# A change to a kernel

A Trainium2 kernel in Tile. Each change is traced through the code before it is run; then its result is given, and at the end why.

## The inputs

From the reference program:

~~~python
D_MODEL = 1024
BATCH = 1
SEQ = 256
DEPTH = 2
HEAD_DIM = 64
ATTN_SCALE = HEAD_DIM ** -0.5
ROPE_THETA = 10000.0
Q_BLOCK = 128
NEG_INF = -1e30
NORM_EPS = 1e-6
A_HEADS = D_MODEL // (4 * HEAD_DIM)
A_KV_HEADS = max(1, A_HEADS // 2)
A_WINDOW = 128
B_HEADS = D_MODEL // (4 * HEAD_DIM)
B_KV_HEADS = 1
CMP_STRIDE = 16
CMP_LEN = 2 * CMP_STRIDE
CMP_HIDDEN = 4 * HEAD_DIM
SLC_LEN = 64
SLC_TOPK = 16
NSA_WINDOW = 512
SLC_FORCED_SCORE = 1e9
C_HEAD_DIM = 128
C_HEADS = D_MODEL // (2 * C_HEAD_DIM)
CONV_WIDTH = 4
GDN_CHUNK = 64
D_FF_RAW = -(-8 * D_MODEL // 3)
D_FF = -(-D_FF_RAW // 256) * 256
A_Q = A_HEADS * HEAD_DIM
A_KV = A_KV_HEADS * HEAD_DIM
B_Q = B_HEADS * HEAD_DIM
B_KV = B_KV_HEADS * HEAD_DIM
B_GATES = 3 * B_HEADS
C_QK = C_HEADS * C_HEAD_DIM
MIX_WIDTH = A_Q + B_Q + C_QK
IN_SPLITS = (A_Q, A_KV, A_KV, B_Q, B_KV, B_KV, B_KV, B_KV, B_KV, B_KV, B_GATES, 3 * C_QK, C_QK, C_HEADS, C_HEADS)
IN_WIDTH = sum(IN_SPLITS)
DEPTH_2 = 1
N_MEM = 256
CHUNK = 128
def setup_inputs(seed=0):
    out = dict(first_inputs(seed))
    for name, value in second_inputs(seed + 1).items():
        if name != "x":
            out[name + "_2"] = value
    return out
def setup_inputs(seed=0):
    import zlib
    import numpy as np
    out = dict(_drawn_inputs(seed))
    spreads = {}
    factors = {'ada_b': 2.738,
     'attn_sinks': 8.0,
     'cmp_k_w1': 3.826,
     'cmp_k_w2': 3.483,
     'cmp_pe_k': 8.0,
     'cmp_pe_v': 4.766,
     'gdn_A_log': 3.168,
     'ffn1_norm_2': 5.863,
     'mix_norm_2': 2.848,
     'sgu_ln_g_2': 8.0,
     'sgu_ln_b_2': 8.0,
     'out_norm_a_2': 5.605,
     'out_norm_b_2': 5.472,
     'cross_norm_2': 8.0,
     'mem_norm_2': 8.0,
     'ffn2_norm_2': 8.0,
     'final_norm_2': 2.754}
    for name, (base, spread) in spreads.items():
        noise = np.random.default_rng([zlib.crc32(name.encode()), seed]).standard_normal(out[name].shape)
        drawn = base * np.exp(spread * noise) if base else spread * noise
        out[name] = jnp.asarray(drawn.astype(out[name].dtype))
    for name, factor in factors.items():
        out[name] = (out[name] * factor).astype(out[name].dtype)
    return out
~~~

## The kernel

This version passes the check below. Parts that the changes do not touch are left out, as marked.

~~~python
import math
from collections import OrderedDict
import numpy as np
import concourse.bass as bass
import concourse.tile as tile
from concourse import mybir
F32 = mybir.dt.float32
F32R = mybir.dt.float32r
I32 = mybir.dt.int32
AF = mybir.ActivationFunctionType
OP = mybir.AluOpType
AX = mybir.AxisListType
PSUM = bass.MemoryType.PSUM
D = 1024
S = 256
L = 2
FF = 2816
NF = FF // 128
EPS = 1e-6
LN_EPS = 1e-5
NEG = -1e30
CHUNK_COLS = 1104
A_HEAD_ORDER = (0, 2, 1, 3)
# ... lines 24 to 42 left out
WIN = _win_groups()
def _plan():
# ... lines 45 to 50 left out
        for g, cols in WIN.items():
# ... lines 52 to 79 left out
    out = OrderedDict()
    off = 0
    for k, spec in p.items():
        n = 1024 if spec is None or isinstance(spec, int) else sum(len(s[2]) * len(s[3]) for s in spec)
        out[k] = (off, n, spec)
        off += 128 * n
    return out, off
PLAN, WBIG = _plan()
def _pack_weights(inputs):
    big = np.empty(WBIG, np.float32)
    for k, (off, n, spec) in PLAN.items():
        dst = big[off:off + 128 * n].reshape(128, n)
        if isinstance(spec, int):
            dst[:] = inputs["ada_w"][k[1]][:, 128 * spec:128 * spec + 128].T
            continue
        if spec is None:
            _, l, j = k
            for half, name in enumerate(("cmp_k_w1", "cmp_v_w1")):
                w = inputs[name][l].reshape(32, 64, 256)[4 * j:4 * j + 4]
                dst[64 * half:64 * half + 64] = w.transpose(1, 0, 2).reshape(64, n)
            continue
        o = 0
        for name, l, kcs, cols in spec:
            w = inputs[name][l]
            c0, c1 = cols[0], cols[-1] + 1
            cs = slice(c0, c1) if cols == list(range(c0, c1)) else cols
            for kc in kcs:
                dst[:, o:o + len(cols)] = w[128 * kc:128 * kc + 128, cs]
                o += len(cols)
    return big
class _Cols:
    def __init__(self):
        self.at, self.n = {}, 0
    def add(self, name, n):
        self.at[name] = (self.n, n)
        self.n += n
COLS = _Cols()
for _l in range(L):
    for _n, _c in (("norm_mix", 8), ("norm_ffn", 8), ("ada_b", 48), ("conv", 48), ("gdn_norm", 1),
                   ("pe", 32), ("w2k", 256), ("w2v", 128)):
        COLS.add((_n, _l), _c)
for _n in ("ffn1_norm_2", "mix_norm_2", "out_norm", "cross_norm_2", "mem_norm_2", "ffn2_norm_2", "fin1", "fin2", "sgu_b"):
    COLS.add(_n, 8)
ROWS = _Cols()
for _l in range(L):
    for _n in ("sink", "A_log", "dt"):
        ROWS.add((_n, _l), 4)
ROWS_N = ROWS.n
CONST = _Cols()
for _n, _c in (("ident", 128), ("upper", 128), ("after", 128), ("one", 128), ("ropec", 128), ("ropes", 128),
               ("caus1", 256), ("band1", 256), ("cmpm", 32), ("cmpv", 32), ("sel", 32),
               ("lev", 128), ("levt", 7 * 128), ("dil1", 256), ("freq", 8)):
    CONST.add(_n, _c)
def _consts():
    out = np.zeros((128, CONST.n), np.float32)
    def put(name, a):
        o, n = CONST.at[name]
        out[:, o:o + n] = np.asarray(a, np.float32).reshape(128, n)
    p = np.arange(128)
    r, c = p[:, None], p[None, :]
    put("ident", r == c)
    put("upper", r <= c)
    put("after", r > c)
    put("one", np.ones((128, 128)))
    inv = (np.float32(1.0) / (np.float32(10000.0) ** (np.arange(0, 64, 2, dtype=np.float32) / np.float32(64)))).astype(np.float32)
    cc, ss = np.zeros((128, 2, 64)), np.zeros((128, 2, 64))
    for t in range(2):
        ang = ((t * 128 + p).astype(np.float32)[:, None] * inv[None, :]).astype(np.float32).astype(np.float64)
        cc[:, t] = np.concatenate([np.cos(ang), np.cos(ang)], 1)
        ss[:, t] = np.concatenate([-np.sin(ang), np.sin(ang)], 1)
    put("ropec", cc)
    put("ropes", ss)
    m = np.where(c <= r, 0.0, NEG)
    put("caus1", np.concatenate([np.zeros((128, 128)), m], 1))
# ... lines 154 to 165 left out
    for i in range(7):
        b = 1 << i
        off = (r // (2 * b) == c // (2 * b)) & (r // b % 2 == 0) & (c // b % 2 == 1)
        if i == 0:
            put("lev", -1.0 * off)
        levt[:, i] = -1.0 * off.T
    put("levt", levt)
    def dil(dist):
        n = ((dist >= 0) & (dist <= 128)).astype(int)
        n = n + ((dist >= 0) & (dist % 4 == 0)) + ((dist >= 0) & (dist % 16 == 0))
        return np.where(n > 0, np.log(np.maximum(n, 1)), NEG)
# ... lines 177 to 180 left out
def _pack(inputs):
    i = inputs
    cols = np.zeros((128, COLS.n), np.float32)
    def put(name, a):
        o, n = COLS.at[name]
        cols[:, o:o + n] = a.reshape(128, n)
# ... lines 187 to 222 left out
MARKS = None
def drain(a):
    for _ in a:
        pass
def merge(a, b):
    live = [a, b]
    while live:
        for g in list(live):
            if next(g, live) is live:
                live.remove(g)
class Net:
    def __init__(self, tc, ins, out):
        self.tc, self.nc, self.ins, self.out = tc, tc.nc, ins, out
        self.uid = 0
        self.pre = {}
    def xk(self, m):
        return self.x[:, m]
    def x2(self, b):
        return self.x[:, 2 * b:2 * b + 2].rearrange("p a t -> p (a t)")
    def name(self, n):
        self.uid += 1
        return f"{n}_{self.uid}"
    def halt(self, stop):
        self.n_done = getattr(self, "n_done", 0) + 1
        return self.n_done >= stop
    def mark(self, l):
        if MARKS is not None:
            MARKS.append((self.nc.next_id(), l))
    def bank(self, tag, bufs):
        return self.psum.tile([128, 512], F32, tag=self.name("pst"), name=self.name("ps" + tag))
    def ps(self):
        return self.bank("b", 4)
    def pi(self):
        return self.bank("i", 2)
    def pw(self):
        return self.bank("w", 2)
    def slot(self, n, width, dt, tag, bufs):
        nm = self.name(n)
        return self.work.tile([128, width], dt, tag=nm, name=nm)
    def g4(self, n="g4"):
        return self.slot(n, 1024, F32, "s4", self.n4)
    def g2(self, n="g2", dt=F32):
        return self.slot(n, 512, dt, "s2", self.n2)
    def c2(self, n="c2"):
        return self.slot(n, 512, F32, "c2", self.nc2)
    def g1(self, n="g1", dt=F32):
        nm = self.name(n)
        return self.common.tile([128, 256], dt, tag=nm, name=nm)
    def col(self, w, n="col", bufs=2):
        nm = self.name(n)
        return self.common.tile([128, w], F32, name=nm, tag=nm)
    def cc(self, name):
        o, n = CONST.at[name]
        return self.consts[:, o:o + n]
    def pc(self, name):
        o, n = COLS.at[name]
        return self.colt[:, o:o + n]
    def pr(self, name):
        o, n = ROWS.at[name]
        return self.rowt[:, o:o + n]
    def fetch(self, key, tag="raw", bufs=5):
        off, n, _ = PLAN[key]
        cols = CHUNK_COLS if tag == "raw" else 1024
        raw = self.raw.tile([128, cols], F32, tag=tag, name=self.name("raw"), bufs=bufs)
        w = self.ins["wbig"]
        self.nc.sync.dma_start(raw[:, :n], bass.AP(tensor=w.tensor, offset=w.offset + off, ap=[[n, 128], [1, n]]))
        return raw[:, :n]
    def ahead(self, keys):
        for k in keys:
            self.pre[k] = self.weight(k)
    def weight(self, key):
        if key in self.pre:
            return self.pre.pop(key)
        r = self.fetch(key)
        n = PLAN[key][1]
        hi = self.hl.tile([128, CHUNK_COLS], F32R, tag="hi", name=self.name("hi"))
        lo = self.hl.tile([128, CHUNK_COLS], F32R, tag="lo", name=self.name("lo"))
        self.nc.scalar.activation(hi[:, :n], r, AF.Copy)
        self.nc.vector.tensor_tensor(lo[:, :n], r, hi[:, :n].bitcast(F32), op=OP.subtract)
        return hi[:, :n], lo[:, :n]
    def mm(self, out, lhsT, rhs, start=True, stop=True):
        self.nc.tensor.matmul(out, lhsT, rhs, start=start, stop=stop)
    def mm3(self, out, l, r, start, stop):
        self.mm(out, l[0], r[0], start, False)
        self.mm(out, l[0], r[1], False, False)
        self.mm(out, l[1], r[0], False, stop)
    def tr(self, out, in_):
        self.nc.tensor.transpose(out, in_, self.cc("ident"))
    def b3(self, a, n):
        return a[:, None, :].to_broadcast([128, n, a.shape[1]])
    def bc(self, a, n):
        return a[:, :, None].to_broadcast([128, a.shape[1], n])
    def rstd(self, dst, src, n, scale, eps):
        self.nc.vector.tensor_scalar(dst, src, scale, eps, op0=OP.mult, op1=OP.add)
        self.nc.gpsimd.tensor_tensor(dst, dst, self.mhalf[:, :n], op=OP.pow)
    def row_rstd(self, halves, outs):
        n = len(halves)
        ss, r = self.col(2, "ss"), self.col(1, "rs")
        for i, (a, o) in enumerate(zip(halves, outs)):
            self.nc.scalar.activation(o, a, AF.Square, accum_out=ss[:, i:i + 1])
        if n == 2:
            self.nc.vector.tensor_tensor(ss[:, 0:1], ss[:, 0:1], ss[:, 1:2], op=OP.add)
        self.rstd(r, ss[:, 0:1], 1, 1.0 / (512 * n), EPS)
        return r
    def normed(self, halves, outs):
        r = self.row_rstd(halves, outs)
        for a, o in zip(halves, outs):
            self.nc.vector.tensor_scalar(o, a, r, None, op0=OP.mult)
    def split(self, src, hi, lo):
        self.nc.scalar.activation(hi, src, AF.Copy)
        self.nc.vector.tensor_tensor(lo, src, hi.bitcast(F32), op=OP.subtract)
    def to_hT(self, xn, scale, hi, lo, kcs):
        nc = self.nc
        banks = [self.ps() for _ in range(len(kcs) // 2)]
        for t in range(2):
            for i, kc in enumerate(kcs):
                o = (i % 2) * 256 + t * 128
                c = kc % 4 * 128
                self.tr(banks[i // 2][:, o:o + 128], xn[t][kc // 4][:, c:c + 128])
        for i, kc in enumerate(kcs):
            p, s = banks[i // 2][:, (i % 2) * 256:(i % 2) * 256 + 256], scale[:, kc:kc + 1]
            nc.scalar.activation(hi(kc), p, AF.Copy, scale=s)
            nc.vector.scalar_tensor_tensor(lo(kc), p, s, hi(kc).bitcast(F32), op0=OP.mult, op1=OP.subtract)
    def square(self, b, gain=None):
        sq = self.c2("sq2")
        if gain is None:
            self.nc.scalar.activation(sq, self.x2(b), AF.Square)
        else:
            for j in range(2):
                m = 2 * b + j
                self.nc.scalar.activation(sq[:, j * 256:j * 256 + 256], self.xk(m), AF.Square, scale=gain[:, m:m + 1])
        if b == 3:
            return [sq[:, :256], sq[:, 256:]]
        s = self.g1("sqs")
        self.nc.vector.tensor_tensor(s, sq[:, :256], sq[:, 256:], op=OP.add)
        return [s]
    def sums(self, sq):
        p = self.pi()
        for i, s in enumerate(sq):
            for t in range(2):
                self.mm(p[:, t:t + 1], s[:, t * 128:t * 128 + 128], self.cc("one")[:, 0:1], i == 0 and t == 0,
                        i == len(sq) - 1 and t == 1)
        return p[:, :2]
    def spread(self, r):
        p = self.pi()
        for t in range(2):
            self.mm(p[:, t * 128:t * 128 + 128], r[:, t:t + 1].to_broadcast([128, 128]), self.cc("ident"))
        return p[:, :256]
    def token_rstd(self, sq):
        r = self.col(2, "trs")
        self.rstd(r, self.sums(sq), 2, 1.0 / D, EPS)
        return r
    def norm_block(self, m, R, scale, shift, hi, lo):
        v, act = self.nc.vector, self.nc.scalar
        t = self.g1("hv")
        v.scalar_tensor_tensor(t, self.xk(m), scale[:, m:m + 1], R, op0=OP.mult, op1=OP.mult)
        if shift is None:
            self.split(t, hi(m), lo(m))
        else:
            b = shift[:, m:m + 1]
            act.activation(hi(m), t, AF.Identity, bias=b)
            v.scalar_tensor_tensor(lo(m), t, b, hi(m).bitcast(F32), op0=OP.add, op1=OP.subtract)
    def scaled(self, m, scale, hi, lo):
        s = scale[:, m:m + 1]
        self.nc.scalar.activation(hi(m), self.xk(m), AF.Copy, scale=s)
        self.nc.vector.scalar_tensor_tensor(lo(m), self.xk(m), s, hi(m).bitcast(F32), op0=OP.mult, op1=OP.subtract)
    def new_hT(self):
        t = [self.hpool.tile([128, 8, 256], F32R, tag=n, name=self.name(n)) for n in ("hhi", "hlo")]
        return [lambda kc, a=a: a[:, kc] for a in t]
    def pairs(self, n=4):
        t = [[self.common.tile([128, 512], F32R, tag="oT", name=self.name("oT"), bufs=8) for _ in range(2)] for _ in range(n)]
        return [lambda kc, w=w: t[kc // 2][w][:, (kc % 2) * 256:(kc % 2) * 256 + 256] for w in range(2)], t
    def norm_hT(self, sq, scale, shift=None, dst=None):
        self.mark("norm")
        hi, lo = dst or self.new_hT()
        R = self.spread(self.token_rstd(sq))
        for m in range(8):
            self.norm_block(m, R, scale, shift, hi, lo)
        return hi, lo
    def ws(self, keys, hT, turns=False):
        p = self.pw()
        n = len(keys)
        w = [[a.rearrange("p (k c) -> p k c", k=8) for a in self.weight(key)] for key in keys] if turns else None
        order = [(j, kc) for kc in range(8) for j in range(n)] if turns else [(j, kc) for j in range(n) for kc in range(8)]
        for j, kc in order:
            if not turns and kc == 0:
                w = {j: [a.rearrange("p (k c) -> p k c", k=8) for a in self.weight(keys[j])]}
            o = p[:, j * 256:j * 256 + 256]
            if turns:
                first, last = (j, kc) == order[0], (j, kc) == order[-1]
            else:
                first, last = kc == 0, kc == 7
            self.mm3(o, (w[j][0][:, kc], w[j][1][:, kc]), (hT[0](kc), hT[1](kc)), first, last)
        return p
    def tok(self, keys, hT, outs):
        n = 8 // len(keys)
        for i, key in enumerate(keys):
            wh, wl = (a.rearrange("p (k c) -> p k c", k=n) for a in self.weight(key))
            for t in range(2):
                ts = slice(t * 128, t * 128 + 128)
                for k in range(n):
                    kc = n * i + k
                    self.mm3(outs[t], (hT[0](kc)[:, ts], hT[1](kc)[:, ts]), (wh[:, k], wl[:, k]), kc == 0, kc == 7)
    def accs(self):
        return [self.ps() for _ in range(4)]
    def into(self, accs, m, l, w, first, last):
        o = accs[m // 2][:, (m % 2) * 256:(m % 2) * 256 + 256]
        ms = slice(m * 128, m * 128 + 128)
        self.mm3(o, (w[0][:, ms], w[1][:, ms]), l, first and m % 2 == 0, last and m % 2 == 1)
    def rows(self, accs, t, l, w, first, last):
        ts = slice(t * 128, t * 128 + 128)
        for h in range(2):
            hs = slice(h * 512, h * 512 + 512)
            self.mm3(accs[t][h], (l[0][:, ts], l[1][:, ts]), (w[0][:, hs], w[1][:, hs]), first, last)
    def project(self, name, l, oT, accs, after=(), late=2):
        key = lambda j: (name, l, j) if l is not None else (name, j)
        self.mark("proj")
        for j in range(8 - late):
# ... lines 441 to 443 left out
        ws = [self.weight(key(j)) for j in range(8 - late, 8)]
        self.ahead(after)
        for b in range(4):
            for i, w in enumerate(ws):
                j = 8 - late + i
                for m in (2 * b, 2 * b + 1):
                    self.into(accs, m, (oT[0](j), oT[1](j)), w, False, j == 7)
    def setup(self):
        nc, ins = self.nc, self.ins
        self.mark("pre")
        self.consts = self.fix.tile([128, CONST.n], F32, name="constt")
        self.colt = self.fix.tile([128, COLS.n], F32, name="colt")
        self.rowt = self.fix.tile([128, ROWS_N], F32, name="rowt")
        self.x = self.fix.tile([128, 8, S], F32, name="xres")
        self.mhalf = self.fix.tile([128, 8], F32, name="mhalf")
        self.crow = self.fix.tile([128, D], F32, name="crow")
        nc.scalar.dma_start(self.colt, ins["cols"])
        nc.scalar.dma_start(self.consts[:, :128], ins["consts"][:, :128])
        nc.vector.memset(self.mhalf, -0.5)
        r = ins["c"]
        nc.scalar.dma_start(self.crow, bass.AP(tensor=r.tensor, offset=r.offset, ap=[[0, 128], [1, D]]))
        nc.scalar.activation(self.crow, self.crow, AF.Silu)
        self.mod = {}
    def setup2(self):
        nc, ins = self.nc, self.ins
        nc.scalar.dma_start(self.consts[:, 128:], ins["consts"][:, 128:])
        r = ins["rows"]
        nc.scalar.dma_start(self.rowt, bass.AP(tensor=r.tensor, offset=r.offset, ap=[[0, 128], [1, ROWS_N]]))
    def ada(self, l, js):
        nc = self.nc
        self.mark("ada")
        if l not in self.mod:
            self.mod[l] = self.fix.tile([128, 48], F32, name=f"mod{l}")
        m = self.mod[l]
        for j in js:
            w = self.fetch(("ada", l, j), "side", 2)
            self.nc.vector.tensor_tensor_reduce(w, w, self.crow, 1.0, 0.0, OP.mult, OP.add, m[:, j:j + 1])
    def ada_bias(self, l, j0, j1):
        m = self.mod[l][:, j0:j1]
        self.nc.vector.tensor_tensor(m, m, self.pc(("ada_b", l))[:, j0:j1], op=OP.add)
    def mod_scale(self, l, norm, which):
        s = self.col(8, "msc")
        self.nc.vector.scalar_tensor_tensor(s, self.mod[l][:, 8 * which:8 * which + 8], 1.0, self.pc((norm, l)),
                                            op0=OP.add, op1=OP.mult)
        return s
    def residual(self, accs, gate=None, factor=None, scale=None, gain=None):
        v = self.nc.vector
        self.mark("resid")
        hT = self.new_hT() if scale is not None else None
        out, out2 = [], []
        for b in range(4):
            if gate is not None:
                for m in (2 * b, 2 * b + 1):
                    a = accs[b][:, (m % 2) * 256:(m % 2) * 256 + 256]
                    v.scalar_tensor_tensor(self.xk(m), a, gate[:, m:m + 1], self.xk(m), op0=OP.mult, op1=OP.add)
            elif factor is not None:
                v.scalar_tensor_tensor(self.x2(b), accs[b], factor, self.x2(b), op0=OP.mult, op1=OP.add)
            else:
                v.tensor_tensor(self.x2(b), accs[b], self.x2(b), op=OP.add)
            if scale is not None:
                for m in (2 * b, 2 * b + 1):
                    self.scaled(m, scale, *hT)
            else:
                out += self.square(b)
        if scale is not None:
            for b in range(4):
                out += self.square(b)
                if gain is not None:
                    out2 += self.square(b, gain)
        res = [out] + ([out2] if gain is not None else [])
        return (res, hT) if scale is not None else out
    def spread_sb(self, r):
        R = self.common.tile([128, 256], F32, tag="R", name=self.name("R"), bufs=1)
        self.nc.scalar.activation(R, self.spread(r), AF.Copy)
        return R
    def ffn(self, b, hT, side=None, R=None, after=()):
        nc = self.nc
        self.mark("ffn")
        accs = self.accs()
        p = self.ws([("gate", b, 0), ("up", b, 0)], hT, True)
        late = []
        for f in range(NF):
            a, hi, lo = self.g1("fa"), self.g1("fhi", F32R), self.g1("flo", F32R)
            if R is not None:
                s = self.c2("gu")
# ... lines 529 to 550 left out
        return accs
    def sigmoid_cols(self, dst, src):
        nc = self.nc
        nc.scalar.activation(dst, src, AF.Exp, scale=-1.0)
        nc.vector.tensor_scalar(dst, dst, 1.0, None, op0=OP.add)
        nc.vector.reciprocal(dst, dst)
    def softplus_cols(self, dst, y, n):
        v = self.nc.vector
        a, s, s2, q = (self.col(n, f"sp{i}") for i in range(4))
# ... lines 560 to 571 left out
        v.scalar_tensor_tensor(dst, y, 0.0, q, op0=OP.max, op1=OP.add)
    def mixer(self, l, hT, after=()):
# ... lines 574 to 576 left out
        vt = self.work.tile([128, 2, 276], F32, tag="vt", name=self.name("vt"))
# ... lines 578 to 609 left out
        G = []
# ... lines 611 to 622 left out
        hi, oT = self.pairs()
        self.attention(l, hT, vt, gates, kcf, vcmp, oT)
        accs = self.accs()
# ... lines 626 to 643 left out
    def head(self, l, hT, g, i, w, dT, eg, egr, beta):
# ... lines 645 to 649 left out
        qkv = self.work.tile([128, 3, 256], F32, tag="qkv", name=self.name("qkv"))
# ... lines 651 to 663 left out
        sq = self.c2("sq")
# ... lines 665 to 703 left out
    def inverse(self, w):
# ... lines 705 to 709 left out
        N, X, E = w["N"], self.c2("X"), self.c2("E")
        v.tensor_tensor(u4(X), u4(N), self.b3(self.cc("lev"), 4), op=OP.mult)
        v.tensor_tensor(u4(X), u4(X), self.b3(self.cc("ident"), 4), op=OP.add)
# ... lines 713 to 782 left out
    def compress(self, l, hT, out):
# ... lines 784 to 815 left out
        hT1, hv, kcf, vcmp = (self.work.tile([128] + s, F32, tag=n, name=self.name(n)) for n, s in
# ... lines 817 to 833 left out
    def masked(self, out, src, mask, mx):
        self.nc.vector.tensor_tensor_reduce(out, src, mask, 1.0, -3.0e38, OP.add, OP.max, mx)
    def attention(self, l, hT, vt, gates, kcf, vcmp, oT):
# ... lines 837 to 839 left out
        C = cc("ropec").rearrange("p (t d) -> p t d", t=2)
# ... lines 841 to 862 left out
        def fm(srcs, scale, n):
            p = self.ps()
            for j, s in enumerate(srcs):
                for t in range(2):
                    self.tr(p[:, j * 256 + t * 128:j * 256 + t * 128 + 128], s(t))
            o = self.g2(n)
            act.activation(o, p, AF.Copy, scale=scale)
            return o.rearrange("p (j t) -> p j t", j=2)
# ... lines 871 to 891 left out
        sc = self.work.tile([128, 2, 4, 16], F32, tag="sc", name=self.name("sc"))
        pc = self.work.tile([128, 2, 4, 32], F32, tag="pcm", name=self.name("pcm"))
# ... lines 894 to 916 left out
        PA = []
# ... lines 918 to 966 left out
        PB = {}
        for t in range(2):
            nk = 128 * (t + 1)
            mask = cc("caus1")[:, 128:] if t == 0 else cc("caus1")
            for heads in ((0, 2), (1, 3)) if t == 0 else ((0,), (1,), (2,), (3,)):
                n = 2 * len(heads)
                p = self.ps()
# ... lines 974 to 993 left out
        for h in range(4):
            if h % 2 == 0:
# ... lines 996 to 1000 left out
                k1 = self.g2("k1Tb")
                act.activation(k1, p, AF.Copy)
            p = self.ps()
            for br in range(2):
                for t in range(2):
                    o = br * 256 + t * 128
                    self.tr(p[:, o:o + 128], PB[t, h, br][:, 0:128])
            k0 = self.g2("k0Tb")
            act.activation(k0, p, AF.Copy)
            rows = slice(64 * (h % 2), 64 * (h % 2) + 64)
            oc = (h // 2) * 256
            self.mm(po[rows, oc:oc + 256], vcmp[:, h], pcT, True, False)
            for br in range(2):
                vs = slice(128 + 64 * br, 192 + 64 * br)
                self.mm(po[rows, oc:oc + 256], vt[:, 0, vs], k0[:, br * 256:br * 256 + 256], False, False)
                o = (2 * (h % 2) + br) * 128
                self.mm(po[rows, oc + 128:oc + 256], vt[:, 1, vs], k1[:, o:o + 128], False, br == 1)
        self.split(po, *oT[1])
    def row_bcast(self, name, n, off=0):
        r = self.ins[name]
        t = self.g2("row")
        self.nc.scalar.dma_start(t[:, :n], bass.AP(tensor=r.tensor, offset=r.offset + off, ap=[[0, 128], [1, n]]))
        return t
    def mem_load(self):
        for b in range(4):
            self.nc.sync.dma_start(self.x[:, 2 * b:2 * b + 2], self.ins["mem"][:, 2 * b:2 * b + 2])
    def mem_kv(self):
        nc = self.nc
        self.memk = self.dram.tile([128, 2048], F32, name="memk")
        self.memv = self.dram.tile([128, 2048], F32, name="memv")
        mT, _ = self.pairs()
        self.norm_hT([s for b in range(4) for s in self.square(b)], self.pc("mem_norm_2"), dst=mT)
        for b in range(4):
            self.nc.scalar.dma_start(self.x[:, 2 * b:2 * b + 2], self.ins["x"][:, 2 * b:2 * b + 2])
        self.mark("mem")
        for j in range(4):
            p = self.ws([("wk", 2 * j), ("wk", 2 * j + 1)], mT, j == 0)
            k = self.g2("memk")
            nc.scalar.activation(k, p, AF.Copy)
            nc.sync.dma_start(self.memk[:, 512 * j:512 * j + 512], k)
        accs = [[self.ps() for _ in range(2)] for _ in range(2)]
        for j in range(8):
            w = self.weight(("wv", j))
            for t in range(2):
                self.rows(accs, t, (mT[0](j), mT[1](j)), w, j == 0, j == 7)
        for t in range(2):
            for h in range(2):
                k = self.g2("memv")
                nc.scalar.activation(k, accs[t][h], AF.Copy)
                o = t * 1024 + h * 512
                nc.sync.dma_start(self.memv[:, o:o + 512], k)
    def angles(self):
        nc = self.nc
        v = nc.vector
        self.mark("angles")
        pi = self.work.tile([128, 2], I32, tag="posi", name="posi")
        nc.scalar.dma_start(pi, self.ins["pos"])
        pf, ang = self.col(2, "pf"), self.col(16, "ang")
        v.tensor_copy(pf, pi)
        v.tensor_tensor(ang.rearrange("p (t f) -> p t f", t=2), self.b3(self.cc("freq"), 2), self.bc(pf, 8), op=OP.mult)
        c1 = 6.28125
        c2 = float((np.array([2 * math.pi - c1], np.float32).view(np.uint32) & np.uint32(0xFFFFF000)).view(np.float32)[0])
        c3 = 2 * math.pi - c1 - c2
        out = []
        for shift in (0.25, 0.0):
            n, r = self.col(16, "rn"), self.col(16, "rr2")
            magic = 12582912.0
            v.tensor_scalar(n, ang, 1.0 / (2 * math.pi), shift, op0=OP.mult, op1=OP.add)
            v.tensor_scalar(n, n, magic, None, op0=OP.add)
            v.tensor_scalar(n, n, magic, None, op0=OP.subtract)
            for c in (c1, c2, c3):
                v.scalar_tensor_tensor(r, n, -c, ang if c == c1 else r, op0=OP.mult, op1=OP.add)
            if shift:
                v.tensor_scalar(r, r, math.pi / 2, None, op0=OP.add)
            v.tensor_scalar(r, r, 3.1415925, -3.1415925, op0=OP.min, op1=OP.max)
            nc.scalar.activation(r, r, AF.Sin)
            out.append(r.rearrange("p (t f) -> p t f", t=2))
        return out
    def mixer2(self, hT, r, cs, sn, after=()):
        nc, cc = self.nc, self.cc
        v, act = nc.vector, nc.scalar
        self.mark("2.gelu")
        lng, lnb = self.row_bcast("lng", 512), self.row_bcast("lnb", 512)
        wsg = self.g4("wsg")
        nc.scalar.dma_start(wsg.rearrange("p (g i) -> p g i", g=8), self.ins["sguw"])
        w8 = wsg.rearrange("p (g i) -> p g i", g=8)
        v.tensor_tensor(w8, w8, self.b3(cc("upper"), 8), op=OP.mult)
        def proj(n):
            ps = [self.pw() for _ in range(2)]
            self.tok([("win2", n, h) for h in range(4)], hT, ps)
            return ps
        vg, u = self.g4("vg"), self.g4("u")
        pv = proj(1)
        for t in range(2):
            x = vg[:, t * 512:t * 512 + 512]
            act.activation(x, pv[t], AF.Gelu, scale=r[:, t:t + 1])
            xg = x.rearrange("p (g c) -> p g c", g=8)
            mu, var = self.col(8, "mu"), self.col(8, "var")
            v.tensor_reduce(mu, xg, op=OP.add, axis=AX.X)
            v.tensor_scalar(mu, mu, 1.0 / 64, None, op0=OP.mult)
            v.tensor_tensor(xg, xg, self.bc(mu, 64), op=OP.subtract)
            sq = self.g2("vsq")
            act.activation(sq, x, AF.Square)
            v.tensor_reduce(var, sq.rearrange("p (g c) -> p g c", g=8), op=OP.add, axis=AX.X)
            self.rstd(var, var, 8, 1.0 / 64, LN_EPS)
# ... lines 1106 to 1111 left out
        yT, _ = self.pairs()
# ... lines 1113 to 1116 left out
        for g in range(8):
            o = pm[g // 4][:, (g % 4) * 128:(g % 4) * 128 + 128]
            self.mm(o.rearrange("p (n c) -> p n c", n=2), w8[:, g], vt[:, :, g])
        sb = self.pc("sgu_b")
        for t in range(2):
            mx = self.g2("mixed")
# ... lines 1123 to 1130 left out
        for which in range(2):
            ps = proj(2 + which)
            x = self.g4("qk2")
            for t in range(2):
                act.activation(x[:, t * 512:t * 512 + 512], ps[t], AF.Copy, scale=r[:, t:t + 1])
            for t in range(2):
                h8 = x[:, t * 512:t * 512 + 512].rearrange("p (h d) -> p h d", h=8)
                x1, x2 = h8[:, :, 0:8], h8[:, :, 8:16]
                tm = [self.work.tile([128, 8, 8], F32, tag="rot2", name=self.name("rot2")) for _ in range(4)]
                cb, sb2 = (self.b3(a[:, t], 8) for a in (cs, sn))
                v.tensor_tensor(tm[0], x1, cb, op=OP.mult)
                v.tensor_tensor(tm[1], x2, sb2, op=OP.mult)
# ... lines 1143 to 1158 left out
        for t in range(2):
            act.activation(va[:, t * 512:t * 512 + 512], ps[t], AF.Copy, scale=r[:, t:t + 1])
        self.mark("2.dil")
        P = {}
        sums = [self.col(8, "sums2") for _ in range(2)]
        for t in range(2):
            nk = 128 * (t + 1)
            mask = cc("dil1")[:, 128:] if t == 0 else cc("dil1")
            hb = 4 // (t + 1)
            for b in range(8 // hb):
# ... lines 1169 to 1181 left out
                for kb in range(t + 1):
# ... lines 1183 to 1185 left out
                    pt = self.g2("pt2")
                    act.activation(pt[:, :hb * 128], p[:, :hb * 128], AF.Copy)
                    for i in range(hb):
                        P[t, heads[i], kb] = pt[:, i * 128:i * 128 + 128]
            p = self.pi()
            for h in range(8):
                for kb in range(t + 1):
# ... lines 1193 to 1196 left out
            v.tensor_tensor(yb.rearrange("p (h e) -> p h e", h=8), p.rearrange("p (h e) -> p h e", h=8),
                            self.bc(sums[t], 64), op=OP.mult)
            self.normed([yb], [y[t][:, 512:]])
        y = [[a[:, :512], a[:, 512:]] for a in y]
        self.to_hT(y, self.pc("out_norm"), yT[0], yT[1], range(0, 4))
        self.to_hT(y, self.pc("out_norm"), yT[0], yT[1], range(4, 8))
        accs = self.accs()
        self.project("wout2", None, yT, accs, after)
        return accs
    def cross(self, hT, r, after=()):
        nc = self.nc
        v, act = nc.vector, nc.scalar
        self.mark("cross")
        memk, memv = [self.g2("mk") for _ in range(4)], [self.g4("mv") for _ in range(2)]
        for h in range(4):
            nc.scalar.dma_start(memk[h], self.memk[:, 512 * h:512 * h + 512])
        for t in range(2):
            nc.scalar.dma_start(memv[t], self.memv[:, 1024 * t:1024 * t + 1024])
        oh, oT = self.pairs()
        for h in range(4):
            p = self.ws([("wq", 2 * h), ("wq", 2 * h + 1)], hT, h == 0)
            q = self.g2("xq")
            act.activation(q, p, AF.Copy, scale=1.0 / 16)
            p = self.ps()
            for t in range(2):
                for c in range(2):
                    self.mm(p[:, t * 256:t * 256 + 256], q[:, c * 256 + t * 128:c * 256 + t * 128 + 128],
                            memk[h][:, c * 256:c * 256 + 256], c == 0, c == 1)
            s = self.g2("xs")
            mx, sm = self.col(2, "xm"), self.col(2, "xsm")
            pv = p.rearrange("p (t k) -> p t k", t=2)
            v.tensor_reduce(mx, pv, op=OP.max, axis=AX.X)
            v.scalar_tensor_tensor(mx, mx, -1.0, r, op0=OP.mult, op1=OP.mult)
# ... lines 1230 to 1240 left out
            pt = self.g2("xpt")
            act.activation(pt, p, AF.Copy)
            p = self.ps()
            for e in range(2):
                for kb in range(2):
                    self.mm(p[:, e * 256:e * 256 + 256], memv[kb][:, h * 256 + e * 128:h * 256 + e * 128 + 128],
                            pt[:, kb * 256:kb * 256 + 256], kb == 0, kb == 1)
            self.split(p, *oT[h])
        accs = self.accs()
        self.project("wo", None, oh, accs, after)
        return accs
    def run(self, ctx, stop=99):
        from contextlib import ExitStack
        tc, nc = self.tc, self.nc
        pool = lambda n, b, c=ctx, **k: c.enter_context(tc.tile_pool(name=n, bufs=b, **k))
# ... lines 1256 to 1259 left out
        self.hpool = pool("hT", 1)
        self.dram = pool("dram", 1, space=bass.MemoryType.DRAM)
        self.psum = pool("psum", None, space=PSUM)
        self.n1 = 8
        self.pools = [self.fix, self.common, self.raw, self.hl, self.hpool]
        self.setup()
        def finish(unused=None):
            for t in range(2):
                for k in range(2):
                    p = self.ps()
                    for j in range(4):
                        self.tr(p[:, j * 128:j * 128 + 128], self.xk(4 * k + j)[:, t * 128:t * 128 + 128])
                    o = self.c2("out")
                    nc.scalar.activation(o, p, AF.Copy)
                    nc.sync.dma_start(self.out[t * 128:t * 128 + 128, k * 512:k * 512 + 512], o)
        with ExitStack() as c1:
            self.work = pool("work1", None, c1)
            self.pools.append(self.work)
            self.nc2, self.n2 = 17, 13
            self.mem_load()
            self.setup2()
            self.ada(0, range(0, 16))
            self.ada_bias(0, 0, 16)
            self.mem_kv()
            sq = [s for b in range(4) for s in self.square(b)]
            first = lambda b: [("gate", b, 0), ("up", b, 0)]
            for l in range(L):
                hT = self.norm_hT(sq, self.mod_scale(l, "norm_mix", 1), self.mod[l][:, 0:8])
                sq = self.residual(self.mixer(l, hT, first(l)), gate=self.mod[l][:, 16:24])
                if self.halt(stop): return finish()
                hT = self.norm_hT(sq, self.mod_scale(l, "norm_ffn", 4), self.mod[l][:, 24:32])
                def side(f):
                    if l == 0:
                        js = [(0, 40 + f)] if f < 8 else [(1, j) for j in range(48) if j * 14 // 48 == f - 8]
                        for q, j in js:
                            self.ada(q, [j])
                accs = self.ffn(l, hT, side, after=[("win", 1, "tok", i) for i in range(2)] if l == 0 else first(2))
                if l == 0:
                    self.ada_bias(0, 40, 48)
                    self.ada_bias(1, 0, 48)
                    sq = self.residual(accs, gate=self.mod[l][:, 40:48])
                if self.halt(stop): return finish(self.residual(accs, gate=self.mod[l][:, 40:48]) if l else None)
            g12 = self.col(8, "g12", 1)
            nc.vector.tensor_tensor(g12, self.pc("fin1"), self.pc("ffn1_norm_2"), op=OP.mult)
            sq, hT = self.residual(accs, gate=self.mod[1][:, 40:48], scale=g12, gain=self.pc("fin1"))
        with ExitStack() as c2:
            self.work = pool("work2", None, c2)
            self.pools.append(self.work)
            self.n4, self.n2, self.nc2 = 8, 9, 4
            self.mark("norm")
            v = nc.vector
            r = self.token_rstd(sq[0])
            r2 = self.col(2, "r2")
            v.tensor_tensor(r2, r, r, op=OP.mult)
            v.tensor_tensor(r2, self.sums(sq[1]), r2, op=OP.mult)
            self.rstd(r2, r2, 2, 1.0 / D, EPS)
            v.tensor_tensor(r2, r2, r, op=OP.mult)
            R2 = self.spread_sb(r2)
            R = self.spread(r)
            for m in range(8):
                v.scalar_tensor_tensor(self.xk(m), self.xk(m), self.pc("fin1")[:, m:m + 1], R, op0=OP.mult, op1=OP.mult)
            cs, sn = self.angles()
            accs = self.ffn(2, hT, R=R2, after=[("win2", 1, h) for h in range(2)])
            (sq,), hT = self.residual(accs, factor=0.5, scale=self.pc("mix_norm_2"))
            if self.halt(stop): return finish()
            accs = self.mixer2(hT, self.token_rstd(sq), cs, sn, [("wq", 0), ("wq", 1)])
            (sq,), hT = self.residual(accs, scale=self.pc("cross_norm_2"))
            if self.halt(stop): return finish()
            accs = self.cross(hT, self.token_rstd(sq), first(3))
            (sq,), hT = self.residual(accs, scale=self.pc("ffn2_norm_2"))
            if self.halt(stop): return finish()
            R = self.spread_sb(self.token_rstd(sq))
            diag = self.g4("diag").rearrange("p (m c) -> p m c", m=8)
            for m in range(8):
                v.tensor_scalar(diag[:, m], self.cc("ident"), self.pc("fin2")[:, m:m + 1], None, op0=OP.mult)
            sq = self.residual(self.ffn(3, hT, R=R), factor=0.5)
            if self.halt(stop): return finish()
            self.mark("fin")
            banks = {(t, k): (self.pw() if k else self.ps()) for t in range(2) for k in range(2)}
            for k in range(2):
                for j in range(4):
# ... lines 1341 to 1343 left out
            for t in range(2):
                for k in range(2):
# ... lines 1346 to 1350 left out
                    nc.sync.dma_start(self.out[t * 128:t * 128 + 128, k * 512:k * 512 + 512], o)
def build(tc, ins, out, stop=99):
    from contextlib import ExitStack
    with ExitStack() as ctx:
        net = Net(tc, ins, out)
        net.run(ctx, stop)
_OUT = (1, S, D)
def kernel(**inputs):
# ... lines 1359 to 1362 left out
    arrays, ins = {}, {}
    for name, a in packed.items():
        arrays[f"in_{name}_dram"] = a
        ins[name] = nc.dram_tensor(f"in_{name}_dram", a.shape, mybir.dt.from_np(a.dtype), kind="ExternalInput").ap()
    out = nc.dram_tensor("out_0_dram", (S, D), F32, kind="ExternalOutput").ap()
# ... lines 1368 to 1372 left out
~~~

## The check

Each version is built for the chip and then run in the instruction-level simulator with its race detector on. The run must end, and the outputs must be finite and agree with the reference within bounds. A version can fail by a data race, a semaphore race, a deadlock, NaN or inf, wrong values, a read of memory that it has not written, or a refusal by the build. The simulator fills memory that was never written with NaN and refuses most reads of bytes that still belong to an earlier tile. Tile gives a tile its slot at its first write; tiles of one tag take their slots in the order in which the code first writes them, while other ready work may be reordered; a deadlock over slots is found when the kernel is built.

## Change 1, to the kernel above

~~~diff
--- before.py
+++ after.py
@@ -126,7 +126,7 @@
         ROWS.add((_n, _l), 4)
 ROWS_N = ROWS.n
 CONST = _Cols()
-for _n, _c in (("ident", 128), ("upper", 128), ("after", 128), ("one", 128), ("ropec", 128), ("ropes", 128),
+for _n, _c in (("ident", 128), ("one", 128), ("upper", 128), ("after", 128), ("ropec", 128), ("ropes", 128),
                ("caus1", 256), ("band1", 256), ("cmpm", 32), ("cmpv", 32), ("sel", 32),
                ("lev", 128), ("levt", 7 * 128), ("dil1", 256), ("freq", 8)):
     CONST.add(_n, _c)
@@ -343,10 +343,10 @@
             p, s = banks[i // 2][:, (i % 2) * 256:(i % 2) * 256 + 256], scale[:, kc:kc + 1]
             nc.scalar.activation(hi(kc), p, AF.Copy, scale=s)
             nc.vector.scalar_tensor_tensor(lo(kc), p, s, hi(kc).bitcast(F32), op0=OP.mult, op1=OP.subtract)
-    def square(self, b, gain=None):
+    def square(self, b, gain=None, x=None):
         sq = self.c2("sq2")
         if gain is None:
-            self.nc.scalar.activation(sq, self.x2(b), AF.Square)
+            self.nc.scalar.activation(sq, self.x2(b) if x is None else x, AF.Square)
         else:
             for j in range(2):
                 m = 2 * b + j
@@ -382,10 +382,11 @@
             b = shift[:, m:m + 1]
             act.activation(hi(m), t, AF.Identity, bias=b)
             v.scalar_tensor_tensor(lo(m), t, b, hi(m).bitcast(F32), op0=OP.add, op1=OP.subtract)
-    def scaled(self, m, scale, hi, lo):
+    def scaled(self, m, scale, hi, lo, x=None):
         s = scale[:, m:m + 1]
-        self.nc.scalar.activation(hi(m), self.xk(m), AF.Copy, scale=s)
-        self.nc.vector.scalar_tensor_tensor(lo(m), self.xk(m), s, hi(m).bitcast(F32), op0=OP.mult, op1=OP.subtract)
+        x = self.xk(m) if x is None else x
+        self.nc.scalar.activation(hi(m), x, AF.Copy, scale=s)
+        self.nc.vector.scalar_tensor_tensor(lo(m), x, s, hi(m).bitcast(F32), op0=OP.mult, op1=OP.subtract)
     def new_hT(self):
         t = [self.hpool.tile([128, 8, 256], F32R, tag=n, name=self.name(n)) for n in ("hhi", "hlo")]
         return [lambda kc, a=a: a[:, kc] for a in t]
@@ -457,18 +458,18 @@
         self.x = self.fix.tile([128, 8, S], F32, name="xres")
         self.mhalf = self.fix.tile([128, 8], F32, name="mhalf")
         self.crow = self.fix.tile([128, D], F32, name="crow")
-        nc.scalar.dma_start(self.colt, ins["cols"])
-        nc.scalar.dma_start(self.consts[:, :128], ins["consts"][:, :128])
+        nc.sync.dma_start(self.colt, ins["cols"])
+        nc.sync.dma_start(self.consts[:, :256], ins["consts"][:, :256])
         nc.vector.memset(self.mhalf, -0.5)
         r = ins["c"]
-        nc.scalar.dma_start(self.crow, bass.AP(tensor=r.tensor, offset=r.offset, ap=[[0, 128], [1, D]]))
+        nc.sync.dma_start(self.crow, bass.AP(tensor=r.tensor, offset=r.offset, ap=[[0, 128], [1, D]]))
         nc.scalar.activation(self.crow, self.crow, AF.Silu)
         self.mod = {}
     def setup2(self):
         nc, ins = self.nc, self.ins
-        nc.scalar.dma_start(self.consts[:, 128:], ins["consts"][:, 128:])
+        nc.sync.dma_start(self.consts[:, 256:], ins["consts"][:, 256:])
         r = ins["rows"]
-        nc.scalar.dma_start(self.rowt, bass.AP(tensor=r.tensor, offset=r.offset, ap=[[0, 128], [1, ROWS_N]]))
+        nc.sync.dma_start(self.rowt, bass.AP(tensor=r.tensor, offset=r.offset, ap=[[0, 128], [1, ROWS_N]]))
     def ada(self, l, js):
         nc = self.nc
         self.mark("ada")
@@ -1019,24 +1020,29 @@
     def row_bcast(self, name, n, off=0):
         r = self.ins[name]
         t = self.g2("row")
-        self.nc.scalar.dma_start(t[:, :n], bass.AP(tensor=r.tensor, offset=r.offset + off, ap=[[0, 128], [1, n]]))
+        self.nc.sync.dma_start(t[:, :n], bass.AP(tensor=r.tensor, offset=r.offset + off, ap=[[0, 128], [1, n]]))
         return t
     def mem_load(self):
+        self.mem = [self.c2("mem") for _ in range(4)]
         for b in range(4):
-            self.nc.sync.dma_start(self.x[:, 2 * b:2 * b + 2], self.ins["mem"][:, 2 * b:2 * b + 2])
+            self.nc.sync.dma_start(self.mem[b].rearrange("p (a t) -> p a t", a=2), self.ins["mem"][:, 2 * b:2 * b + 2])
     def mem_kv(self):
         nc = self.nc
         self.memk = self.dram.tile([128, 2048], F32, name="memk")
         self.memv = self.dram.tile([128, 2048], F32, name="memv")
         mT, _ = self.pairs()
-        self.norm_hT([s for b in range(4) for s in self.square(b)], self.pc("mem_norm_2"), dst=mT)
+        for m in range(8):
+            self.scaled(m, self.pc("mem_norm_2"), *mT, x=self.mem[m // 2][:, (m % 2) * 256:(m % 2) * 256 + 256])
+        r = self.token_rstd([s for b in range(4) for s in self.square(b, x=self.mem[b])])
+        R = self.spread_sb(r)
         for b in range(4):
-            self.nc.scalar.dma_start(self.x[:, 2 * b:2 * b + 2], self.ins["x"][:, 2 * b:2 * b + 2])
+            nc.sync.dma_start(self.x[:, 2 * b:2 * b + 2], self.ins["x"][:, 2 * b:2 * b + 2])
         self.mark("mem")
         for j in range(4):
             p = self.ws([("wk", 2 * j), ("wk", 2 * j + 1)], mT, j == 0)
             k = self.g2("memk")
-            nc.scalar.activation(k, p, AF.Copy)
+            nc.vector.tensor_tensor(k.rearrange("p (a t) -> p a t", a=2), p.rearrange("p (a t) -> p a t", a=2),
+                                    self.b3(R, 2), op=OP.mult)
             nc.sync.dma_start(self.memk[:, 512 * j:512 * j + 512], k)
         accs = [[self.ps() for _ in range(2)] for _ in range(2)]
         for j in range(8):
@@ -1046,7 +1052,7 @@
         for t in range(2):
             for h in range(2):
                 k = self.g2("memv")
-                nc.scalar.activation(k, accs[t][h], AF.Copy)
+                nc.scalar.activation(k, accs[t][h], AF.Copy, scale=r[:, t:t + 1])
                 o = t * 1024 + h * 512
                 nc.sync.dma_start(self.memv[:, o:o + 512], k)
     def angles(self):
@@ -1054,7 +1060,7 @@
         v = nc.vector
         self.mark("angles")
         pi = self.work.tile([128, 2], I32, tag="posi", name="posi")
-        nc.scalar.dma_start(pi, self.ins["pos"])
+        nc.sync.dma_start(pi, self.ins["pos"])
         pf, ang = self.col(2, "pf"), self.col(16, "ang")
         v.tensor_copy(pf, pi)
         v.tensor_tensor(ang.rearrange("p (t f) -> p t f", t=2), self.b3(self.cc("freq"), 2), self.bc(pf, 8), op=OP.mult)
@@ -1082,7 +1088,7 @@
         self.mark("2.gelu")
         lng, lnb = self.row_bcast("lng", 512), self.row_bcast("lnb", 512)
         wsg = self.g4("wsg")
-        nc.scalar.dma_start(wsg.rearrange("p (g i) -> p g i", g=8), self.ins["sguw"])
+        nc.sync.dma_start(wsg.rearrange("p (g i) -> p g i", g=8), self.ins["sguw"])
         w8 = wsg.rearrange("p (g i) -> p g i", g=8)
         v.tensor_tensor(w8, w8, self.b3(cc("upper"), 8), op=OP.mult)
         def proj(n):
@@ -1209,9 +1215,9 @@
         self.mark("cross")
         memk, memv = [self.g2("mk") for _ in range(4)], [self.g4("mv") for _ in range(2)]
         for h in range(4):
-            nc.scalar.dma_start(memk[h], self.memk[:, 512 * h:512 * h + 512])
-        for t in range(2):
-            nc.scalar.dma_start(memv[t], self.memv[:, 1024 * t:1024 * t + 1024])
+            nc.sync.dma_start(memk[h], self.memk[:, 512 * h:512 * h + 512])
+        for t in range(2):
+            nc.sync.dma_start(memv[t], self.memv[:, 1024 * t:1024 * t + 1024])
         oh, oT = self.pairs()
         for h in range(4):
             p = self.ws([("wq", 2 * h), ("wq", 2 * h + 1)], hT, h == 0)
@@ -1277,10 +1283,10 @@
             self.pools.append(self.work)
             self.nc2, self.n2 = 17, 13
             self.mem_load()
+            self.mem_kv()
             self.setup2()
             self.ada(0, range(0, 16))
             self.ada_bias(0, 0, 16)
-            self.mem_kv()
             sq = [s for b in range(4) for s in self.square(b)]
             first = lambda b: [("gate", b, 0), ("up", b, 0)]
             for l in range(L):
~~~

### Trace

1. The diff in order:
   - `CONST`: "one" moves to columns 128:256, and "upper" and "after" shift to 256:384 and 384:512.
   - `square` and `scaled`: optional source `x`.
   - `setup`: loads move to the sync queue, and the first consts piece becomes `:256`.
   - `setup2`: loads move to sync, and the second piece becomes `256:`.
   - `row_bcast`, `angles`, `mixer2`, `cross`: loads move from scalar to sync.
   - `mem_load`: four `c2("mem")` tiles [128,512] in place of `self.x`.
   - `mem_kv`: operands are scaled by the norm weight only. The token factor `r` goes on afterwards, through `R` (common tag "R", bufs=1) for K and through `scale=r[:, t:t+1]` for V.
   - `run`: `mem_kv` runs before `setup2` and `ada`.

2. Constants. Does any early read reach columns not yet loaded? `sums` reads `self.cc("one")[:, 0:1]`, column 128. `spread` reads "ident", 0:128. `setup` writes 0:256 before both. The old first piece covered only 0:128, so the table reorder and the wider slice belong together. `setup2` writes from 256, the exact complement. `put` and `cc` both look offsets up by name, so the shifted names stay consistent. Part of `_consts` is left out, but every printed access goes by name.

3. Other early reads in `mem_kv`. `self.pc("mem_norm_2")` lies in `colt`, loaded whole in `setup`. `self.mhalf` is memset there. Weights come from `wbig`. `rowt`, `crow` and `mod` are not read. After `mem_kv`, `setup2` precedes `ada`, `norm_hT` and the mixer, so the first readers of upper, rope and rows still follow their writers in the code.

4. The mem tiles. For b=0 the DMA writes `self.mem[0]` viewed as [128,2,256] from `ins["mem"][:, 0:2]`; for b=3 it reads `[:, 6:8]`. All 512 columns get written. `scaled` for m=0 reads mem[0][0:256], m=5 reads mem[2][256:512], and m=7 reads mem[3][256:512]. `square(b, x=self.mem[b])` reads all 512, with output `sq` of the same width. b=3 returns two halves and the others one sum, so five entries reach `sums`. Every read follows a complete write.

5. Is anything relying on `self.x` having held mem? The old norm read `xk(m)`; the new code reads only the mem tiles. The x loads now write `self.x` for the first time, with four blocks covering 0:8. `sq = [... self.square(b)]` in `run` comes after `mem_kv`, so it sees x. The old write-after-read wait on `self.x` disappears together with the reads it protected.

6. The algebra. Formerly the operand was mem·g·rstd. The token factor is constant over the contracted feature axis, so it commutes with the product. For K, `ws` output is [feature, token]: o = p[:, j*256 : j*256+256], with tokens on the free axis. `spread` computes out[i,c] = Σk r[k]·ident[k,c] = r[c], for t=0 in columns 0:128 and t=1 in 128:256. `b3(R, 2)` repeats the 256 tokens for both halves, shape [128,2,256], and matches `p` and `k`. For V, `rows` uses tokens `t*128:t*128+128` as stationary columns, so `accs[t][h]` has tokens on partitions, and `r[:, t:t+1]` is that half's column. `sums` makes the same layout, with sq slice t as stationary and tokens on partitions. Both factors land on the right axis.

7. Precision and finiteness. hi is the float32r copy of mem·g and lo the remainder, as `scaled` already does for the other norms. The remainder is relative to the value, so leaving out the rstd beforehand does not widen the relative error. `rstd` adds EPS before the -0.5 power. No overflow source appears.

8. Operand legality. The new vector `tensor_tensor` has one PSUM input, `p`, and one SBUF input, `R`, with a zero-step broadcast; the output is F32 in SBUF. The Trainium skill allows at most one PSUM tensor input to a VectorE instruction, and this has one. The ScalarE copy with a [128,1] scale from PSUM is within what an ACTIVATE takes.

9. PSUM accumulation. `spread` writes two 128-column groups in one bank, each with start and stop. The second start clears written bits for the bank but leaves data in place, per the Trainium skill on PSUM, and no later matmul adds to the first group. In `sums`, only i=0, t=0 starts, and column 1 finds its bit clear and overwrites. Both hold for the new caller.

10. Slots of tag "R", one buffer. First writes: mem `R`, then `R2` in the second half, then the final `R`. Mem `R` is last read by the K multiply at j=3, and nothing that this multiply waits on needs a later R. `R2` is read in `ffn(2)`, before the final `R`. No cycle. For "oT", the eight tiles are first written in order hi0, lo0, hi1, lo1 and so on, as created; after `scaled` the readers are the K and V matmuls.

11. Space. The mem tiles add 4 × 2048 bytes per partition to the work pool, live from the start until `scaled` and `square` finish. At that point the attention and mixer tiles are not yet live. The pool is opened with `None` for bufs and its setup lines are partly left out, so a total cannot be formed; the mem tiles die before the heavy phase.

12. Queue change. Could moving loads to sync lose an order? The Trainium skill says two DMAs on one queue are not ordered and the dependent one must wait on the first's completion. For `memk`/`memv`, store and load now both sit on sync. They are tiles of the DRAM pool, so their write and read regions are tracked and the load gets a wait on the store's semaphore. Other moved loads read inputs, and their consumers (the `Silu` on `crow`, for instance) now depend across engines with tracked waits.

13. Can the single sync queue block itself? `memk` loads in `cross` wait on stores issued far earlier, whose source copies need only weights fetched before them. The `consts[:, 256:]` load sits behind `mem_kv`'s fetches, whose five raw slots are freed by matmul preparation that needs only columns 0:256. No wait points forward.

14. Weighing: no fault was found. The riskiest access is the early read of "one" before `setup2`, closed by `self.consts[:, :256]` with the reordered table; next is the DRAM round trip on one queue, closed by tracked tiles. What remains open is pool space in the unseen set-up. The forecast is a pass.

Verdict before the run: it passes the check (chance of passing: 86 in 100).

### Result

The version passed the check.

## Why change 1 passed

A near version read memory that it had not written, or went out of bounds:

~~~text
RuntimeError: Attempt to read data for sbuf tensor constt_75 (id: 6) accessed memory that's uninitialized
~~~

From that version to this one:

~~~diff
--- before.py
+++ after.py
@@ -127,5 +127,5 @@
 ROWS_N = ROWS.n
 CONST = _Cols()
-for _n, _c in (("ident", 128), ("upper", 128), ("after", 128), ("one", 128), ("ropec", 128), ("ropes", 128),
+for _n, _c in (("ident", 128), ("one", 128), ("upper", 128), ("after", 128), ("ropec", 128), ("ropes", 128),
                ("caus1", 256), ("band1", 256), ("cmpm", 32), ("cmpv", 32), ("sel", 32),
                ("lev", 128), ("levt", 7 * 128), ("dil1", 256), ("freq", 8)):
@@ -460,5 +460,5 @@
         self.crow = self.fix.tile([128, D], F32, name="crow")
         nc.sync.dma_start(self.colt, ins["cols"])
-        nc.sync.dma_start(self.consts[:, :128], ins["consts"][:, :128])
+        nc.sync.dma_start(self.consts[:, :256], ins["consts"][:, :256])
         nc.vector.memset(self.mhalf, -0.5)
         r = ins["c"]
@@ -468,5 +468,5 @@
     def setup2(self):
         nc, ins = self.nc, self.ins
-        nc.sync.dma_start(self.consts[:, 128:], ins["consts"][:, 128:])
+        nc.sync.dma_start(self.consts[:, 256:], ins["consts"][:, 256:])
         r = ins["rows"]
         nc.sync.dma_start(self.rowt, bass.AP(tensor=r.tensor, offset=r.offset, ap=[[0, 128], [1, ROWS_N]]))
~~~

The change calls `self.mem_kv()` before `self.setup2()`, so everything `mem_kv` reads from `constt` must come from the first load. Inside it, `token_rstd` calls `sums`, which reads `self.cc("one")[:, 0:1]`, and `spread_sb` calls `spread`, which reads `self.cc("ident")`.

In this version "ident" is columns 0 to 127 and "one" is columns 128 to 255. `nc.sync.dma_start(self.consts[:, :256], ins["consts"][:, :256])` stands in `setup`, ahead of both reads, and `setup2` fills the rest from 256.

The near version kept "one" fourth in the table, at columns 384 to 511, and loaded only `:128` in `setup`. When `sums` ran, column 384 had no earlier writer in code order, since the load of `128:` came later in `setup2`. The message names `constt_75` as uninitialized. It does not name the reading instruction, but in the printed code only the matmuls in `sums` read `constt` past column 127 before `setup2`.

The rule comes from the code and the message: a dependency that Tile draws for a read can only point to a write already issued in the code, and the simulator refuses most reads of bytes not yet written, such as this one. Both edits are needed: the wider slice alone would stop at 256, short of 384.

On a chip. No chip run of this version is shown, and a pass in the simulator leaves that open.

The trace in hindsight. Step 2 decided it: it found the read of "one" at column 128, the first piece of 0:256, and that the reorder and the wider slice belong together. The near version's message confirms that risk.

Step 4 holds: "so five entries reach `sums`" is a correct count (three sums plus two halves). Step 12's "Could moving loads to sync lose an order?" closes on Tile's tracking of DRAM tiles, which the pass supports in the simulator only.

Step 13's "need only weights fetched before them" is too narrow: the copies also need the mem tiles and the factors `R` and `r`, which rest on loads issued earlier still.

Step 11 rested on left-out pool lines and formed no total; the pass settles that the build found space. Step 2 leaned on the partly hidden `_consts`, whose printed `put` goes by name. The pass also settles the values argued in step 6.

To carry over. When a block is moved ahead of part of a split table load, list every named slice that the block and its helpers read, and check each column range against the piece already loaded.
